# A change to a kernel

A Trainium2 kernel in raw Bass. Each change is traced through the code before it is run; then its result is given, and at the end why.

## The inputs

From the reference program:

~~~python
D_MODEL = 1024
BATCH = 1
SEQ = 512
DEPTH = 1
N_META = 16
RET_HEADS = 4
RET_QK_HEAD = 128
RET_V_HEAD = 256
RET_CHUNK = 128
ROPE_BASE = 10000.0
HY_WIDTH = D_MODEL
HY_SHORT_CONV = 3
HY_EMB_DIM = 33
HY_FILTER_ORDER = 64
HY_FAST_DECAY_PCT = 0.3
HY_SLOW_DECAY_PCT = 1.5
HY_DECAY_TARGET = 1e-2
N_EXPERTS = 16
EC_CAPACITY = 2
D_FF_EXPERT = 2 * D_MODEL
RMS_EPS = 1e-6
RET_QK_W = RET_HEADS * RET_QK_HEAD
RET_V_W = RET_HEADS * RET_V_HEAD
IN_SPLITS = (RET_QK_W, RET_QK_W, RET_V_W, RET_V_W, 3 * HY_WIDTH, D_MODEL, D_MODEL)
IN_PROJ_W = sum(IN_SPLITS)
kernel_name = 'hybrid_retention_hyena_ecmoe_encoder'
_drawn_inputs = setup_inputs
def setup_inputs(seed: int = 0) -> dict:
    key = jax.random.key(seed)
    ks = iter(jax.random.split(key, 40))
    f32 = jnp.float32
    L = DEPTH
    def nrm(shape, scale):
        return jax.random.normal(next(ks), shape, f32) * scale
    hh = jnp.arange(RET_HEADS, dtype=f32)
    decay_base = jnp.log(2.0 ** (5.0 + hh) - 1.0)
    return {
        'x': nrm((BATCH, SEQ, D_MODEL), 1.0),
        'meta_tokens': nrm((N_META, D_MODEL), 1.0),
        'norm1_g': 1.0 + nrm((L, D_MODEL), 0.01),
        'w_in': nrm((L, D_MODEL, IN_PROJ_W), D_MODEL ** -0.5),
        'ret_decay_fwd': decay_base[None] + nrm((L, RET_HEADS), 0.1),
        'ret_decay_bwd': decay_base[None] + nrm((L, RET_HEADS), 0.1),
        'ret_head_norm_g': 1.0 + nrm((L, RET_V_W), 0.01),
        'w_ret_out': nrm((L, RET_V_W, D_MODEL), RET_V_W ** -0.5),
        'hy_conv_w': nrm((L, HY_SHORT_CONV, 3 * HY_WIDTH), HY_SHORT_CONV ** -0.5),
        'hy_conv_b': nrm((L, 3 * HY_WIDTH), 0.01),
        'hy_filt_w1': nrm((L, HY_EMB_DIM, HY_FILTER_ORDER), HY_EMB_DIM ** -0.5),
        'hy_filt_b1': nrm((L, HY_FILTER_ORDER), 0.01),
        'hy_filt_w2': nrm((L, HY_FILTER_ORDER, HY_FILTER_ORDER), HY_FILTER_ORDER ** -0.5),
        'hy_filt_b2': nrm((L, HY_FILTER_ORDER), 0.01),
        'hy_filt_w3': nrm((L, HY_FILTER_ORDER, HY_FILTER_ORDER), HY_FILTER_ORDER ** -0.5),
        'hy_filt_b3': nrm((L, HY_FILTER_ORDER), 0.01),
        'hy_filt_freq': 1.0 + nrm((L, HY_FILTER_ORDER), 0.01),
        'hy_filt_w4': nrm((L, HY_FILTER_ORDER, 2 * HY_WIDTH), 0.1 * HY_FILTER_ORDER ** -0.5),
        'hy_skip': nrm((L, HY_WIDTH), 1.0),
        'w_hy_out': nrm((L, HY_WIDTH, D_MODEL), HY_WIDTH ** -0.5),
        'w_o': nrm((L, D_MODEL, D_MODEL), D_MODEL ** -0.5),
        'norm2_g': 1.0 + nrm((L, D_MODEL), 0.01),
        'w_router': nrm((L, D_MODEL, N_EXPERTS), D_MODEL ** -0.5),
        'w_exp_gate': nrm((L, N_EXPERTS, D_MODEL, D_FF_EXPERT), D_MODEL ** -0.5),
        'w_exp_up': nrm((L, N_EXPERTS, D_MODEL, D_FF_EXPERT), D_MODEL ** -0.5),
        'w_exp_down': nrm((L, N_EXPERTS, D_FF_EXPERT, D_MODEL), D_FF_EXPERT ** -0.5),
        'final_norm_g': 1.0 + nrm((D_MODEL,), 0.01),
    }
def setup_inputs(seed=0):
    import zlib
    import numpy as np
    out = dict(_drawn_inputs(seed))
    spreads = {}
    factors = {'norm1_g': 4.359,
     'ret_head_norm_g': 64.0,
     'hy_conv_b': 5.168,
     'hy_filt_b1': 8.0,
     'hy_filt_b2': 8.0,
     'hy_filt_b3': 8.0,
     'hy_filt_freq': 8.0,
     'norm2_g': 40.832,
     'final_norm_g': 31.413}
    for name, (base, spread) in spreads.items():
        noise = np.random.default_rng([zlib.crc32(name.encode()), seed]).standard_normal(out[name].shape)
        drawn = base * np.exp(spread * noise) if base else spread * noise
        out[name] = __import__('jax').numpy.asarray(drawn.astype(out[name].dtype))
    for name, factor in factors.items():
        out[name] = (out[name] * factor).astype(out[name].dtype)
    return out
~~~

## The kernel

This version passes the check below. Parts that the changes do not touch are left out, as marked.

~~~python
from contextlib import ExitStack
import concourse.bass as bass
from concourse import mybir
F32 = mybir.dt.float32
F16 = mybir.dt.float16
U32 = mybir.dt.uint32
ALU = mybir.AluOpType
ACT = mybir.ActivationFunctionType
AX_X = mybir.AxisListType.X
D, SEQ, NMETA, HEADS, DK, DV = 1024, 512, 16, 4, 128, 256
T = SEQ + NMETA
E, FF = 16, 2048
CAP = 2 * T // E
ROUNDS = -(-CAP // 8)
GR = -(-CAP // 32)
EPS = 1e-6
KD = D // 128
TS = [(0, NMETA)] + [(NMETA + 128 * i, 128) for i in range(SEQ // 128)]
NT = len(TS)
CUT = TS[3][0]
P0 = 512 - CUT
CW = 256
HALF = 512
UW = TS[-1][0] + T
U0 = TS[-1][0]
W_S = 2.0 ** 8
Z_S = 2.0 ** -2
F_S = 2.0 ** 6
G_S = 2.0 ** -8
YA_S = 2.0 ** -4
YB_S = 2.0 ** -6
MIX_S = 2.0 ** -4
MAGIC = 1.5 * 2.0 ** 23
TWO_PI = 6.283185307179586
PI_HI = 6.28125
PI_LO = TWO_PI - PI_HI
PI_IN = 3.1415925
C_G1, C_RG, C_CW, C_CB, C_SK, C_DF, C_DB, C_WR, N_PAR = 0, 8, 16, 88, 112, 120, 124, 128, 256
C_TOK, C_EPS, N_CON = 0, 5, 8
F_W1, F_W2, F_W3, F_B, F_FQ, N_FP = 0, 64, 128, 192, 195, 196
def chunk_list():
    out = []
    for hf in range(2):
        for part in (1, 2, 0):
            out += [("w_in", 3072 + D * part + HALF * hf + CW * c) for c in range(2)]
    out += [("w_in", CW * c) for c in range(4)]
    out += [("w_in", 1024 + CW * c) for c in range(4)]
    out += [("w_in", 2048 + CW * c) for c in range(4)]
    for c in range(4):
        out += [("w_in", 6144 + CW * c), ("w_ret_out", CW * c)]
    for c in range(4):
        out += [("w_in", 7168 + CW * c), ("w_hy_out", CW * c)]
    out += [("w_o", CW * c) for c in range(4)]
    return out
CHUNKS = chunk_list()
NCH = len(CHUNKS)
C_Q, C_V, C_GR, C_A, C_B, C_O = 12, 16, 20, 24, 32, 40
MOE_CH = 12
SLOTS = 6
def job_list():
    jobs = []
    def add(name, sem, count):
        jobs.append((name, sem, count))
# ... lines 64 to 122 left out
JOBS = job_list()
AT = {name: n for n, (name, _, _) in enumerate(JOBS)}
NJ = len(JOBS)
LAST_JOB = []
# ... lines 127 to 143 left out
SEMS = ("consts filt_params dft_fwd dft_inv win tables rows2 h_tok h_again g_rows moe_consts out_stored "
# ... lines 145 to 148 left out
        "dec_exp dec_ln dec_neg mask_arg mask_ready rot_mul rot_a rot_ready v_evac sc_ready sq_ready rms_root rms_inv "
        "silu_ready og_ready yain_prod yain_hi yain_split gate_ready mix_a mix_b mix_sum mix_hi mix_split h_add "
        "rms2_sq rms2_root rms2_inv xn2_ready xt_evac lg_zero logits_in lg_sub lg_exp lg_aff work_in "
        "idx_found xn2_hi xn2_lo cols_in blk_ready idx_row sel_ready xe_done xcur_pad chain "
        "xcur_ready chunk_used st_ready silu_g hid_ready hidt_done hidt_ready ye_act ye_dve scat_done moe_add "
        "fin_sq fin_root fin_inv fin_ready").split()
def build(nc, A, out):
    ctx = ExitStack()
    with ctx:
        base = (nc.sbuf_base + 63) // 64 * 64
        SM, XN, YA, YB = 0, 4096, 4096 + 21120, 4096 + 2 * 21120
        RAW = YB + 16896
        SPL = RAW + 24576
        TOP = SPL + 24576
        END = TOP + SLOTS * 16384
        ctx.enter_context(nc.sbuf_tensor("arena", [128, (END + base - nc.sbuf_base) // 4 + 8], F32))
        def sb(name, shape, dt, off):
            return nc.alloc_sbuf_tensor_at(name, shape, dt, offset=base + off)
        S = {n: ctx.enter_context(nc.semaphore("s_" + n)) for n in SEMS}
        raw_in = [ctx.enter_context(nc.semaphore(f"s_raw_in{i}")) for i in range(3)]
        slot_in = [ctx.enter_context(nc.semaphore(f"s_slot_in{i}")) for i in range(SLOTS)]
        ps_all = ctx.enter_context(nc.psum_tensor("ps_all", [128, 4096], F32))
        par = sb("par", [128, N_PAR], F32, SM)
        con = sb("con", [128, N_CON], F32, SM + 1024)
        ident = sb("ident", [128, 128], F32, SM + 1056)
# ... lines 174 to 194 left out
        st = sb("st", [CAP, SEQ], F32, YB)
        ye = sb("ye", [CAP, D], F32, YB + 2048)
        junk2 = sb("junk2", [128, D], F32, YB + 2048 + 4096)
        hidt = sb("hidt", [128, GR, 4, 128], F32, YB + 2048 + 8192)
        xcur = sb("xcur", [128, KD, 32 * GR], F32, XN)
        sel = sb("sel", [128, NT, CAP], F16, XN + 3072)
        hid = sb("hid", [128, GR, 512], F32, XN + 4096)
        hg = sb("hg", [128, GR, 512], F32, XN + 4096 + 6144)
        raw = [sb(f"raw{i}", [128, KD, CW], F32, RAW + 8192 * i) for i in range(3)]
        wsp = [sb(f"wsp{i}", [128, 2, KD, CW], F16, SPL + 8192 * i) for i in range(3)]
        g2b = sb("g2b", [128, D], F32, RAW)
# ... lines 206 to 210 left out
        xn2p = sb("xn2p", [128, NT, 2, D], F16, SPL)
        work = sb("work", [E, T], F32, SPL + 20480)
        slot = [sb(f"slot{i}", [128, 4096], F32, TOP + 16384 * i) for i in range(SLOTS)]
        upad = [sb(f"upad{i}", [128, T + 2], F32, TOP + 2144 * i) for i in range(2)]
        acc = [sb(f"acc{i}", [128, T], F32, TOP + 4288 + 2112 * i) for i in range(2)]
        zt_c = sb("zt_c", [128, 4, T], F32, TOP + 8512)
        fp_ = sb("filt_sum_parts", [128, NT, 2, HALF], F16, TOP + 16960)
# ... lines 218 to 247 left out
        def pair(n, a=0, b=1024, p=128):
            q = n % 4
            return ps_all[0:p, 1024 * q + a:1024 * q + b]
        def full(n, p0=0, p1=128):
            q = n % 4
            return ps_all[p0:p1, 1024 * q + P0:1024 * q + P0 + T]
        def dram(ap):
            return ap
        w = {k: A[k][0].rearrange("(k p) n -> p k n", p=128) for k in ("w_in", "w_ret_out", "w_hy_out", "w_o")}
        w_gate, w_up, w_down = A["w_exp_gate"][0], A["w_exp_up"][0], A["w_exp_down"][0]
        def moe_src(e, c):
            if c < 8:
                q = c % 4
                m = w_gate if c < 4 else w_up
                return m[e].rearrange("(p k) n -> p k n", k=KD)[:, 2 * q:2 * q + 2, :]
            return w_down[e].rearrange("(j p s) n -> j p s n", j=4, s=4)[c - 8]
        def moe_dst(c):
            s = slot[c % SLOTS][:, :]
            return s.rearrange("p (k n) -> p k n", k=2 if c < 8 else 4)
# ... lines 267 to 271 left out
            def load_chunk(n):
                if n >= 3:
                    sp.wait_ge(S["raw_lo"], n - 2)
                name, c0 = CHUNKS[n]
                sp.dma_start(raw[n % 3][:, :, :], w[name][:, :, c0:c0 + CW]).then_inc(raw_in[n % 3], 16)
            def load_first(c):
                sp.dma_start(moe_dst(c), moe_src(0, c)).then_inc(slot_in[c], 16)
# ... lines 279 to 309 left out
            def load(e, c, used):
                if c != 8:
                    sp.wait_ge(S["chunk_used"], used + 1 if c == 7 else used)
                sp.dma_start(moe_dst(c), moe_src(e, c)).then_inc(slot_in[c % SLOTS], 16)
# ... lines 314 to 360 left out
        def _(act):
# ... lines 362 to 366 left out
            def raw_hi(n):
                if n >= NCH:
                    return
                act.wait_ge(raw_in[n % 3], 16 * (n // 3 + 1))
                if n >= 3:
                    act.wait_ge(S["tile_done"], LAST_JOB[n - 3] + 1)
                nc.scalar.activation(wsp[n % 3][:, 0, :, :], raw[n % 3][:, :, :], ACT.Copy, scale=W_S).then_inc(S["raw_hi"], 1)
# ... lines 374 to 385 left out
            def sine(l):
                act.wait_ge(S["filt_red"], l + 1)
                nc.scalar.activation(hdn[:, :], farg[:, :], ACT.Sin).then_inc(S["sin_ready"], 1)
            def u_evac(u):
                hf, r = divmod(u, 12)
                part, i = divmod(r, 4)
                j = AT[("U", hf, (1, 2, 0).index((1, 2, 0)[part]), i)]
                ct = (8, 16, 0)[part] + 4 * hf + i
                act.wait_ge(S["tile_done"], j + 1)
                if u >= 2:
                    act.wait_ge(S["u_used"], u - 1)
                nc.scalar.activation(upad[u % 2][:, 1:T + 1], full(j), ACT.Copy, scale=1.0 / W_S).then_inc(S["u_evac"], 1)
                nc.scalar.activation(acc[u % 2][:, :], full(j), ACT.Identity, scale=cw[:, ct:ct + 1],
                                     bias=par[:, C_CB + ct:C_CB + ct + 1]).then_inc(S["u_evac"], 1)
# ... lines 400 to 466 left out
            for c in range(4):
                raw_hi(C_GR + 2 + c)
                for j in (2 * c, 2 * c + 1):
# ... lines 470 to 473 left out
                    act.wait_ge(S["yain_prod"], j + 1)
                    nc.scalar.activation(yain[:, j, 0, :], tb[j % 2][:, :], ACT.Copy).then_inc(S["yain_hi"], 1)
            for c in range(4):
                raw_hi(C_A + 2 + 2 * c)
                for j in (2 * c, 2 * c + 1):
                    act.wait_ge(S["tile_done"], AT[("GA", j)] + 1)
                    if j >= 2:
                        act.wait_ge(S["mix_a"], j - 1)
                    nc.scalar.activation(sgt[j % 2][:, :], full(AT[("GA", j)]), ACT.Sigmoid, scale=1.0 / W_S).then_inc(S["gate_ready"], 1)
                raw_hi(C_A + 3 + 2 * c)
            for c in range(4):
                raw_hi(C_B + 2 + 2 * c)
                for j in (2 * c, 2 * c + 1):
# ... lines 487 to 489 left out
                    else:
                        act.wait_ge(S["mix_a"], KD)
                    nc.scalar.activation(sgt[j % 2][:, :], full(AT[("GB", j)]), ACT.Sigmoid, scale=1.0 / W_S).then_inc(S["gate_ready"], 1)
                raw_hi(C_B + 3 + 2 * c)
                for j in (2 * c, 2 * c + 1):
                    act.wait_ge(S["mix_sum"], j + 1)
                    nc.scalar.activation(mixp[:, j, 0, :], tb[j % 2][:, :], ACT.Copy).then_inc(S["mix_hi"], 1)
            raw_hi(C_O + 2)
            raw_hi(C_O + 3)
            for k, (_, p) in enumerate(TS):
# ... lines 500 to 503 left out
                act.wait_ge(S["rms2_sq"], k + 1)
                nc.scalar.activation(root[0:p, k:k + 1], ss[0:p, k:k + 1], ACT.Sqrt, bias=eps[0:p, :], scale=1.0 / D).then_inc(S["rms2_root"], 1)
            for k, (_, p) in enumerate(TS):
                act.wait_ge(S["xn2_ready"], k + 1)
                if k == 0:
                    act.wait_ge(S["tile_done"], AT[("WO", 3, NT - 1)] + 1)
                nc.scalar.activation(xn2p[0:p, k, 0, :], xn2[0:p, k, :], ACT.Copy).then_inc(S["xn2_hi"], 1)
            for j in range(KD):
                act.wait_ge(S["tile_done"], AT[("XT", j)] + 1)
                nc.scalar.activation(xn2t[:, j, :], full(AT[("XT", j)]), ACT.Copy).then_inc(S["xt_evac"], 1)
            act.wait_ge(S["lg_sub"], 1)
            nc.scalar.activation(lgs[:, :, :], lgs[:, :, :], ACT.Exp).then_inc(S["lg_exp"], 1)
            def evac_x(e):
                act.wait_ge(S["xe_done"], e + 1)
                for b in range(2):
                    src = ps_all[:, 3072 + 512 * b:3072 + 512 * b + 4 * CAP].rearrange("p (k c) -> p k c", k=4)
                    nc.scalar.activation(xcur[:, 4 * b:4 * b + 4, 0:CAP], src, ACT.Copy).then_inc(S["xcur_ready"], 1)
            act.wait_ge(S["xcur_pad"], 1)
            evac_x(0)
            def moe(e, last):
                act.wait_ge(S["chunk_used"], e * MOE_CH + 4)
                nc.scalar.activation(hg[:, :, :].rearrange("p g n -> p (g n)"), ps_all[:, 0:512 * GR], ACT.Silu).then_inc(S["silu_g"], 1)
                if not last:
                    act.wait_ge(S["chunk_used"], e * MOE_CH + 8)
                    evac_x(e + 1)
                act.wait_ge(S["hidt_done"], e + 1)
                nc.scalar.activation(hidt[:, :, :, :].rearrange("p g s c -> p (g s c)"), ps_all[:, 0:512 * GR], ACT.Copy).then_inc(S["hidt_ready"], 1)
                act.wait_ge(S["chunk_used"], e * MOE_CH + 12)
                for g in range(GR):
                    r = min(32, CAP - 32 * g)
                    for nq in range(2):
                        nc.scalar.activation(ye[32 * g:32 * g + r, 256 * nq:256 * nq + 256],
                                             ps_all[32 * nq:32 * nq + r, 1536 + 512 * g:1792 + 512 * g], ACT.Copy).then_inc(S["ye_act"], 1)
            with act.Fori(0, E - 1) as e:
                moe(e, False)
            moe(E - 1, True)
            for k in range(1, NT):
                act.wait_ge(S["moe_add"], (E - 1) * 4 + k)
                if k > 1:
                    act.wait_ge(S["fin_sq"], k - 1)
                nc.scalar.activation(junk2[:, :], h[:, k, :], ACT.Square, accum_out=ss[:, k:k + 1]).then_inc(S["fin_sq"], 1)
                act.wait_ge(S["fin_sq"], k)
                nc.scalar.activation(root[:, k:k + 1], ss[:, k:k + 1], ACT.Sqrt, bias=eps, scale=1.0 / D).then_inc(S["fin_root"], 1)
        @block.vector
        def _(dve):
            chain = [0]
            def link(ins):
                chain[0] += 1
                ins.then_inc(S["chain"], 1)
                dve.wait_ge(S["chain"], chain[0])
            def raw_lo(n):
                if n >= NCH:
                    return
                dve.wait_ge(S["raw_hi"], n + 1)
                nc.vector.scalar_tensor_tensor(wsp[n % 3][:, 1, :, :], raw[n % 3][:, :, :], W_S, wsp[n % 3][:, 0, :, :],
                                               ALU.mult, ALU.subtract).then_inc(S["raw_lo"], 1)
            for i in range(2):
                nc.vector.memset(upad[i][:, 0:1], 0.0).then_inc(S["border"], 1)
                nc.vector.memset(upad[i][:, T + 1:T + 2], 0.0).then_inc(S["border"], 1)
            dve.wait_ge(S["consts"], 48)
            nc.vector.tensor_scalar(cw[:, :], par[:, C_CW + 24:C_CW + 48], 1.0 / W_S, None, ALU.mult).then_inc(S["conv_w"], 1)
            link(nc.vector.tensor_scalar(rgs[:, :], par[:, C_RG:C_RG + 8], YA_S, None, ALU.mult))
            dve.wait_ge(S["rms1_root"], 2)
# ... lines 567 to 696 left out
            def og(hh):
                dve.wait_ge(S["rms_root"], hh + 1)
                link(nc.vector.reciprocal(rs[:, hh, :], rs[:, hh, :]))
                for j2 in range(2):
                    c = 2 * hh + j2
                    nc.vector.scalar_tensor_tensor(qk[:, hh + 4 * j2, :], qk[:, hh + 4 * j2, :], rgs[:, c:c + 1], rs[:, hh, :],
                                                   ALU.mult, ALU.mult).then_inc(S["og_ready"], 1)
# ... lines 704 to 738 left out
                    nc.vector.scalar_tensor_tensor(tb[j % 2][:, :], full(AT[("YB", j)]), MIX_S / (W_S * YB_S), sgt[j % 2][:, :],
                                                   ALU.mult, ALU.mult).then_inc(S["mix_b"], 1)
# ... lines 741 to 746 left out
            for c in range(4):
                if c == 1:
                    raw_lo(C_O + 3)
                for k, (_, p) in enumerate(TS):
                    j = AT[("WO", c, k)]
                    hc = h[0:p, k, CW * c:CW * c + CW]
                    dve.wait_ge(S["tile_done"], j + 1)
                    nc.vector.scalar_tensor_tensor(hc, pair(j, 0, CW, p), 1.0 / (W_S * MIX_S), hc, ALU.mult, ALU.add).then_inc(S["h_add"], 1)
            dve.wait_ge(S["g_rows"], 32)
            for k, (_, p) in enumerate(TS):
# ... lines 757 to 761 left out
            for k, (_, p) in enumerate(TS):
                dve.wait_ge(S["xn2_hi"], k + 1)
                nc.vector.tensor_tensor(xn2p[0:p, k, 1, :], xn2[0:p, k, :], xn2p[0:p, k, 0, :], ALU.subtract).then_inc(S["xn2_lo"], 1)
            link(nc.vector.memset(lgs[:, 0, :], 0.0))
            j = AT[("L",)]
# ... lines 767 to 771 left out
            nc.vector.tensor_tensor(lgs[:, :, :], lgs[:, :, :], lmax[:, :].unsqueeze(2).to_broadcast([128, NT, E]),
                                    ALU.subtract).then_inc(S["lg_sub"], 1)
            dve.wait_ge(S["lg_exp"], 1)
            link(nc.vector.tensor_reduce(lsum[:, :], lgs[:, :, :], AX_X, ALU.add))
# ... lines 776 to 782 left out
            for r in range(ROUNDS):
# ... lines 784 to 786 left out
                if r < ROUNDS - 1:
                    link(nc.vector.match_replace(work[:, :], v8, work[:, :], -1.0))
            nc.vector.tensor_copy(idxf[:, :], idxu[:, :]).then_inc(S["idx_found"], 1)
            dve.wait_ge(S["idx_found"], 1)
            dve.wait_ge(S["moe_consts"], 32)
            nc.vector.tensor_tensor(blki[:, :, :], idxf[:, 0:CAP].unsqueeze(1).to_broadcast([E, E, CAP]),
                                    blk[:, :].rearrange("p (e c) -> p e c", e=E), ALU.mult).then_inc(S["blk_ready"], 1)
            dve.wait_ge(S["xt_evac"], KD)
            dve.wait_ge(S["xn2_lo"], NT)
            nc.vector.memset(xcur[:, :, :], 0.0).then_inc(S["xcur_pad"], 1)
            j = AT[("C",)]
            dve.wait_ge(S["tile_done"], j + 1)
            nc.vector.tensor_copy(cols[:, :], pair(j, 0, 2 * E, CAP)).then_inc(S["cols_in"], 1)
            for i in range(2):
                j = AT[("R", i)]
                dve.wait_ge(S["tile_done"], j + 1)
                nc.vector.tensor_copy(idxb[:, T * i:T * i + T], full(j)).then_inc(S["idx_row"], 1)
            dve.wait_ge(S["cols_in"], 1)
            dve.wait_ge(S["idx_row"], 2)
            def select(e):
                for k, (_, p) in enumerate(TS):
                    nc.vector.tensor_scalar(sel[0:p, k, :], idxb[0:p, bass.ds(e * CAP, CAP)], con[0:p, C_TOK + k:C_TOK + k + 1], None,
                                            ALU.is_equal).then_inc(S["sel_ready"], 1)
            select(0)
            def moe(e, last):
                if not isinstance(e, int) or e:
                    dve.wait_ge(S["scat_done"], e * 4)
                nc.vector.tensor_scalar(st[:, :], iota[0:CAP, NMETA:T], cols[:, bass.ds(e, 1)], cols[:, bass.ds(e + E, 1)],
                                        ALU.is_equal, ALU.mult).then_inc(S["st_ready"], 1)
                if not last:
                    dve.wait_ge(S["xe_done"], e + 1)
                    select(e + 1)
                dve.wait_ge(S["silu_g"], e + 1)
                dve.wait_ge(S["chunk_used"], e * MOE_CH + 8)
                nc.vector.tensor_tensor(hid[:, :, :].rearrange("p g n -> p (g n)"), ps_all[:, 512 * GR:1024 * GR],
                                        hg[:, :, :].rearrange("p g n -> p (g n)"), ALU.mult).then_inc(S["hid_ready"], 1)
                dve.wait_ge(S["chunk_used"], e * MOE_CH + 12)
                for g in range(GR):
                    r = min(32, CAP - 32 * g)
                    for nq in range(2, 4):
                        nc.vector.tensor_copy(ye[32 * g:32 * g + r, 256 * nq:256 * nq + 256],
                                              ps_all[32 * nq:32 * nq + r, 1536 + 512 * g:1792 + 512 * g]).then_inc(S["ye_dve"], 1)
                for k in range(1, NT):
                    dve.wait_ge(S["scat_done"], e * 4 + k)
                    b = (3072, 0)[k % 2]
                    nc.vector.tensor_tensor(h[:, k, :], ps_all[:, b:b + D], h[:, k, :], ALU.add).then_inc(S["moe_add"], 1)
            with dve.Fori(0, E - 1) as e:
                moe(e, False)
            moe(E - 1, True)
            for k in range(1, NT):
# ... lines 837 to 841 left out
        def _(pe):
            def begin(name):
                n = AT[name]
                if n >= 4:
                    _, sem, count = JOBS[n - 4]
                    pe.wait_ge(S[sem], count)
                return n
            def end(ins):
                ins.then_inc(S["tile_done"], 1)
            def wide(n, p, terms):
                for i, (l, r) in enumerate(terms):
                    for a, b, c in ((0, CUT, P0), (CUT, T, 512)):
                        last = nc.tensor.matmul(pair(n, c, c + b - a, p), l, r[:, a:b],
                                                start=i == 0, stop=i == len(terms) - 1)
                return last
            def three(l, r):
                return [(l[0], r[0]), (l[0], r[1]), (l[1], r[0])]
            def project(n, c, i, src):
                ws = wsp[c % 3]
                terms = []
                for k in range(KD):
                    terms += three([ws[:, q, k, 128 * i:128 * i + 128] for q in range(2)], [src[:, k, q, :] for q in range(2)])
                return wide(n, 128, terms)
            def tokens(n, c, k, src):
                s0, p = TS[k]
                ws = wsp[c % 3]
                i = 0
                for kk in range(KD):
                    for l, r in three([src[:, kk, q, s0:s0 + p] for q in range(2)], [ws[:, q, kk, :] for q in range(2)]):
                        last = nc.tensor.matmul(pair(n, 0, CW, p), l, r, start=i == 0, stop=i == 3 * KD - 1)
                        i += 1
                return last
            def chunk(c):
                pe.wait_ge(S["raw_lo"], c + 1)
                pe.wait_ge(S["raw_hi"], c + 1)
            def filt(l):
                if l == 0:
                    pe.wait_ge(S["filt_params"], 48)
                    n = begin(("H", 0))
                    end(wide(n, 64, [(fpar[0:33, F_W1:F_W1 + 64], feat[:, :])]))
                else:
                    pe.wait_ge(S["sin_ready"], l)
                    n = begin(("H", l))
                    f = (F_W1, F_W2, F_W3)[l]
                    end(wide(n, 64, [(fpar[:, f:f + 64], hdn[:, :])]))
# ... lines 887 to 916 left out
                    def spectrum(n, f, srcs):
                        f0, fp = TS[f]
                        for a in range(2):
                            i = 0
                            for k, (s0, p) in enumerate(TS):
                                for l, r in three([dft_f[0:p, k, 2 * a + q, f0:f0 + fp] for q in range(2)],
                                                  [srcs[a][0:p, k, q, :] for q in range(2)]):
                                    last = nc.tensor.matmul(pair(n, 512 * a, 512 * a + 512, fp), l, r, start=i == 0, stop=i == 3 * NT - 1)
                                    i += 1
                        return last
# ... lines 927 to 1028 left out
            n = begin(("C",))
            pe.wait_ge(S["idx_found"], 1)
            for a, src in enumerate((idxf, vals)):
                last = nc.tensor.transpose(pair(n, E * a, E * a + E, CAP), src[:, 0:CAP], ident[0:E, 0:E])
            end(last)
            pe.wait_ge(S["blk_ready"], 1)
            flat = blki[:, :, :].rearrange("p e c -> p (e c)")
            for i in range(2):
                n = begin(("R", i))
                end(wide(n, 128, [(ones[0:E, :], flat[:, T * i:T * i + T])]))
            pe.wait_ge(S["idx_row"], 2)
            def gather(e):
                pe.wait_ge(S["sel_ready"], (e + 1) * NT)
                for kk in range(KD):
                    c = 3072 + 512 * (kk // 4) + CAP * (kk % 4)
                    for k, (_, p) in enumerate(TS):
                        for q in range(2):
                            last = nc.tensor.matmul(ps_all[:, c:c + CAP], xn2p[0:p, k, q, kk:kk + KD * 127 + 1:KD], sel[0:p, k, :],
                                                    start=k == 0 and q == 0, stop=k == NT - 1 and q == 1)
                last.then_inc(S["xe_done"], 1)
            pe.wait_ge(S["xn2_lo"], NT)
            pe.wait_ge(S["xn2_hi"], NT)
            gather(0)
            def moe(e, last_one):
                later = not isinstance(e, int) or e
                pe.wait_ge(S["xcur_ready"], e * 2 + 2)
                if later:
                    pe.wait_ge(S["moe_add"], e * 4)
                for c in range(MOE_CH):
                    if c == 4 and later:
                        pe.wait_ge(S["ye_act"], e * 2 * GR)
                        pe.wait_ge(S["ye_dve"], e * 2 * GR)
                    if c == 8:
                        if not last_one:
                            gather(e + 1)
                        pe.wait_ge(S["hid_ready"], e + 1)
                        for g in range(GR):
                            for s in range(4):
                                last = nc.tensor.transpose(ps_all[:, 512 * g + 128 * s:512 * g + 128 * s + 128],
                                                           hid[:, g, s:s + 4 * 127 + 1:4], ident[:, :])
                        last.then_inc(S["hidt_done"], 1)
                        pe.wait_ge(S["hidt_ready"], e + 1)
                    pe.wait_ge(slot_in[c % SLOTS], e * 32 + 16 * (c // SLOTS + 1))
                    ws = moe_dst(c)
                    if c < 8:
                        for kk in range(2):
                            k = 2 * (c % 4) + kk
                            for g in range(GR):
                                b = 512 * (GR * (c // 4) + g)
                                for j in range(4):
                                    last = nc.tensor.matmul(ps_all[32 * j:32 * j + 32, b:b + 512], xcur[:, k, 32 * g:32 * g + 32],
                                                            ws[:, kk, 512 * j:512 * j + 512], start=k == 0, stop=k == KD - 1)
                    else:
                        j = c - 8
                        for s in range(4):
                            for g in range(GR):
                                b = 1536 + 512 * g
                                for nq in range(4):
                                    last = nc.tensor.matmul(ps_all[32 * nq:32 * nq + 32, b:b + 256], hidt[:, g, s, 32 * j:32 * j + 32],
                                                            ws[:, s, 256 * nq:256 * nq + 256], start=j == 0 and s == 0, stop=j == 3 and s == 3)
                    last.then_inc(S["chunk_used"], 1)
                pe.wait_ge(S["ye_act"], e * 2 * GR + 2 * GR)
                pe.wait_ge(S["ye_dve"], e * 2 * GR + 2 * GR)
                pe.wait_ge(S["st_ready"], e + 1)
                if not last_one:
                    pe.wait_ge(S["xcur_ready"], e * 2 + 4)
                for k in range(1, NT):
                    b = (3072, 0)[k % 2]
                    if k > 2:
                        pe.wait_ge(S["moe_add"], e * 4 + k - 2)
                    for n in range(2):
                        last = nc.tensor.matmul(ps_all[:, b + 512 * n:b + 512 * n + 512], st[:, 128 * (k - 1):128 * k],
                                                ye[:, 512 * n:512 * n + 512], start=True, stop=True)
                    last.then_inc(S["scat_done"], 1)
            moe(0, False)
            with pe.Fori(1, E - 1) as e:
# ... lines 1105 to 1109 left out
    def tiles(a):
        o = np.zeros((128, NT) + a.shape[1:], a.dtype)
        for k, (s0, p) in enumerate(TS):
            o[:p, k] = a[s0:s0 + p]
        return o
# ... lines 1115 to 1118 left out
        hi = a.astype(np.float16)
# ... lines 1120 to 1149 left out
def kernel(**inputs):
# ... lines 1151 to 1155 left out
    def by_feature(x):
        return x.reshape(-1, 128).T
# ... lines 1158 to 1164 left out
    w1 = np.zeros((64, 64), f32)
# ... lines 1166 to 1174 left out
    for n, x in arrays.items():
        x = np.ascontiguousarray(x)
        feeds[f"in_{n}"] = x
        aps[n] = nc.dram_tensor(f"in_{n}", x.shape, mb.dt.from_np(x.dtype), kind="ExternalInput").ap()
    out = nc.dram_tensor("out", (1, SEQ, D), F32, kind="ExternalOutput").ap()
# ... lines 1180 to 1183 left out
~~~

## The check

Each version is built for the chip and then run in the instruction-level simulator with its race detector on. The run must end, and the outputs must be finite and agree with the reference within bounds. A version can fail by a data race, a semaphore race, a deadlock, NaN or inf, wrong values, a read of memory that it has not written, or a refusal by the build. The simulator fills memory that was never written with NaN and refuses most reads of bytes that still belong to an earlier tile.

## Change 1, to the kernel above

~~~diff
--- before.py
+++ after.py
@@ -3,6 +3,7 @@
 from concourse import mybir
 F32 = mybir.dt.float32
 F16 = mybir.dt.float16
+BF16 = mybir.dt.bfloat16
 U32 = mybir.dt.uint32
 ALU = mybir.AluOpType
 ACT = mybir.ActivationFunctionType
@@ -12,7 +13,6 @@
 E, FF = 16, 2048
 CAP = 2 * T // E
 ROUNDS = -(-CAP // 8)
-GR = -(-CAP // 32)
 EPS = 1e-6
 KD = D // 128
 TS = [(0, NMETA)] + [(NMETA + 128 * i, 128) for i in range(SEQ // 128)]
@@ -30,6 +30,7 @@
 YA_S = 2.0 ** -4
 YB_S = 2.0 ** -6
 MIX_S = 2.0 ** -4
+HID_S = 2.0 ** -6
 MAGIC = 1.5 * 2.0 ** 23
 TWO_PI = 6.283185307179586
 PI_HI = 6.28125
@@ -55,6 +56,7 @@
 CHUNKS = chunk_list()
 NCH = len(CHUNKS)
 C_Q, C_V, C_GR, C_A, C_B, C_O = 12, 16, 20, 24, 32, 40
+AHEAD = 3
 MOE_CH = 12
 SLOTS = 6
 def job_list():
@@ -149,8 +151,8 @@
         "dec_exp dec_ln dec_neg mask_arg mask_ready rot_mul rot_a rot_ready v_evac sc_ready sq_ready rms_root rms_inv "
         "silu_ready og_ready yain_prod yain_hi yain_split gate_ready mix_a mix_b mix_sum mix_hi mix_split h_add "
         "rms2_sq rms2_root rms2_inv xn2_ready xt_evac lg_zero logits_in lg_sub lg_exp lg_aff work_in "
-        "idx_found xn2_hi xn2_lo cols_in blk_ready idx_row sel_ready xe_done xcur_pad chain "
-        "xcur_ready chunk_used st_ready silu_g hid_ready hidt_done hidt_ready ye_act ye_dve scat_done moe_add "
+        "idx_found xn2_hi xn2_lo cols_in blk_ready idx_row sel_ready xe_done chain w_scaled w_split xcur_hi xcur_lo "
+        "chunk_used st_ready silu_g hid_ready hidt_done hidt_hi hidt_lo ye_ready scat_done moe_add "
         "fin_sq fin_root fin_inv fin_ready").split()
 def build(nc, A, out):
     ctx = ExitStack()
@@ -195,11 +197,11 @@
         st = sb("st", [CAP, SEQ], F32, YB)
         ye = sb("ye", [CAP, D], F32, YB + 2048)
         junk2 = sb("junk2", [128, D], F32, YB + 2048 + 4096)
-        hidt = sb("hidt", [128, GR, 4, 128], F32, YB + 2048 + 8192)
-        xcur = sb("xcur", [128, KD, 32 * GR], F32, XN)
+        hidt = sb("hidt", [128, 2, 16, CAP], F16, YB + 2048 + 8192)
+        xcur = sb("xcur", [128, 2, KD, CAP], F16, XN)
         sel = sb("sel", [128, NT, CAP], F16, XN + 3072)
-        hid = sb("hid", [128, GR, 512], F32, XN + 4096)
-        hg = sb("hg", [128, GR, 512], F32, XN + 4096 + 6144)
+        hid = sb("hid", [CAP, FF], F32, XN + 4096)
+        hg = sb("hg", [CAP, FF], F32, XN + 4096 + 8192)
         raw = [sb(f"raw{i}", [128, KD, CW], F32, RAW + 8192 * i) for i in range(3)]
         wsp = [sb(f"wsp{i}", [128, 2, KD, CW], F16, SPL + 8192 * i) for i in range(3)]
         g2b = sb("g2b", [128, D], F32, RAW)
@@ -211,6 +213,8 @@
         xn2p = sb("xn2p", [128, NT, 2, D], F16, SPL)
         work = sb("work", [E, T], F32, SPL + 20480)
         slot = [sb(f"slot{i}", [128, 4096], F32, TOP + 16384 * i) for i in range(SLOTS)]
+        slot_hi = [t[:, :].bitcast(BF16).rearrange("p (n w) -> p n w", w=2)[:, :, 1] for t in slot]
+        slot_lo = [t[:, :].bitcast(F16).rearrange("p (n w) -> p n w", w=2)[:, :, 0] for t in slot]
         upad = [sb(f"upad{i}", [128, T + 2], F32, TOP + 2144 * i) for i in range(2)]
         acc = [sb(f"acc{i}", [128, T], F32, TOP + 4288 + 2112 * i) for i in range(2)]
         zt_c = sb("zt_c", [128, 4, T], F32, TOP + 8512)
@@ -516,24 +520,39 @@
             def evac_x(e):
                 act.wait_ge(S["xe_done"], e + 1)
                 for b in range(2):
-                    src = ps_all[:, 3072 + 512 * b:3072 + 512 * b + 4 * CAP].rearrange("p (k c) -> p k c", k=4)
-                    nc.scalar.activation(xcur[:, 4 * b:4 * b + 4, 0:CAP], src, ACT.Copy).then_inc(S["xcur_ready"], 1)
-            act.wait_ge(S["xcur_pad"], 1)
+                    src = ps_all[:, 512 * b:512 * b + 4 * CAP].rearrange("p (k c) -> p k c", k=4)
+                    nc.scalar.activation(xcur[:, 0, 4 * b:4 * b + 4, :], src, ACT.Copy).then_inc(S["xcur_hi"], 1)
+            def scale(e, c):
+                act.wait_ge(slot_in[c % SLOTS], e * 32 + 16 * (c // SLOTS + 1))
+                nc.scalar.activation(slot[c % SLOTS][:, :], slot[c % SLOTS][:, :], ACT.Copy, scale=W_S).then_inc(S["w_scaled"], 1)
+            act.wait_ge(S["xn2_lo"], NT)
             evac_x(0)
+            for c in range(AHEAD):
+                scale(0, c)
             def moe(e, last):
+                for c in range(AHEAD, 7):
+                    scale(e, c)
                 act.wait_ge(S["chunk_used"], e * MOE_CH + 4)
-                nc.scalar.activation(hg[:, :, :].rearrange("p g n -> p (g n)"), ps_all[:, 0:512 * GR], ACT.Silu).then_inc(S["silu_g"], 1)
+                nc.scalar.activation(hg[:, :], ps_all[0:CAP, 0:FF], ACT.Silu, scale=1.0 / W_S).then_inc(S["silu_g"], 1)
+                for c in range(7, 10):
+                    scale(e, c)
                 if not last:
                     act.wait_ge(S["chunk_used"], e * MOE_CH + 8)
                     evac_x(e + 1)
-                act.wait_ge(S["hidt_done"], e + 1)
-                nc.scalar.activation(hidt[:, :, :, :].rearrange("p g s c -> p (g s c)"), ps_all[:, 0:512 * GR], ACT.Copy).then_inc(S["hidt_ready"], 1)
+                for b in range(3):
+                    t0, t1 = 7 * b, min(16, 7 * b + 7)
+                    act.wait_ge(S["hidt_done"], e * 3 + b + 1)
+                    nc.scalar.activation(hidt[:, 0, t0:t1, :].rearrange("p t c -> p (t c)"),
+                                         ps_all[:, 1024 + 512 * b:1024 + 512 * b + CAP * (t1 - t0)], ACT.Copy, scale=HID_S).then_inc(S["hidt_hi"], 1)
+                scale(e, 10)
+                scale(e, 11)
+                if not last:
+                    scale(e + 1, 0)
                 act.wait_ge(S["chunk_used"], e * MOE_CH + 12)
-                for g in range(GR):
-                    r = min(32, CAP - 32 * g)
-                    for nq in range(2):
-                        nc.scalar.activation(ye[32 * g:32 * g + r, 256 * nq:256 * nq + 256],
-                                             ps_all[32 * nq:32 * nq + r, 1536 + 512 * g:1792 + 512 * g], ACT.Copy).then_inc(S["ye_act"], 1)
+                nc.scalar.activation(ye[:, :], ps_all[0:CAP, 2560:3584], ACT.Copy, scale=1.0 / (W_S * HID_S)).then_inc(S["ye_ready"], 1)
+                if not last:
+                    for c in range(1, AHEAD):
+                        scale(e + 1, c)
             with act.Fori(0, E - 1) as e:
                 moe(e, False)
             moe(E - 1, True)
@@ -792,8 +811,6 @@
             nc.vector.tensor_tensor(blki[:, :, :], idxf[:, 0:CAP].unsqueeze(1).to_broadcast([E, E, CAP]),
                                     blk[:, :].rearrange("p (e c) -> p e c", e=E), ALU.mult).then_inc(S["blk_ready"], 1)
             dve.wait_ge(S["xt_evac"], KD)
-            dve.wait_ge(S["xn2_lo"], NT)
-            nc.vector.memset(xcur[:, :, :], 0.0).then_inc(S["xcur_pad"], 1)
             j = AT[("C",)]
             dve.wait_ge(S["tile_done"], j + 1)
             nc.vector.tensor_copy(cols[:, :], pair(j, 0, 2 * E, CAP)).then_inc(S["cols_in"], 1)
@@ -808,28 +825,51 @@
                     nc.vector.tensor_scalar(sel[0:p, k, :], idxb[0:p, bass.ds(e * CAP, CAP)], con[0:p, C_TOK + k:C_TOK + k + 1], None,
                                             ALU.is_equal).then_inc(S["sel_ready"], 1)
             select(0)
+            def split_x(e):
+                for b in range(2):
+                    dve.wait_ge(S["xcur_hi"], e * 2 + b + 1)
+                    src = ps_all[:, 512 * b:512 * b + 4 * CAP].rearrange("p (k c) -> p k c", k=4)
+                    nc.vector.tensor_tensor(xcur[:, 1, 4 * b:4 * b + 4, :], src, xcur[:, 0, 4 * b:4 * b + 4, :], ALU.subtract).then_inc(S["xcur_lo"], 1)
+            def split_w(e, c):
+                i = c % SLOTS
+                dve.wait_ge(S["w_scaled"], e * MOE_CH + c + 1)
+                nc.vector.tensor_tensor(slot_lo[i], slot[i][:, :], slot_hi[i], ALU.subtract).then_inc(S["w_split"], 1)
+            split_x(0)
+            for c in range(AHEAD):
+                split_w(0, c)
             def moe(e, last):
-                if not isinstance(e, int) or e:
-                    dve.wait_ge(S["scat_done"], e * 4)
                 nc.vector.tensor_scalar(st[:, :], iota[0:CAP, NMETA:T], cols[:, bass.ds(e, 1)], cols[:, bass.ds(e + E, 1)],
                                         ALU.is_equal, ALU.mult).then_inc(S["st_ready"], 1)
                 if not last:
                     dve.wait_ge(S["xe_done"], e + 1)
                     select(e + 1)
+                for c in range(AHEAD, 10):
+                    split_w(e, c)
                 dve.wait_ge(S["silu_g"], e + 1)
                 dve.wait_ge(S["chunk_used"], e * MOE_CH + 8)
-                nc.vector.tensor_tensor(hid[:, :, :].rearrange("p g n -> p (g n)"), ps_all[:, 512 * GR:1024 * GR],
-                                        hg[:, :, :].rearrange("p g n -> p (g n)"), ALU.mult).then_inc(S["hid_ready"], 1)
-                dve.wait_ge(S["chunk_used"], e * MOE_CH + 12)
-                for g in range(GR):
-                    r = min(32, CAP - 32 * g)
-                    for nq in range(2, 4):
-                        nc.vector.tensor_copy(ye[32 * g:32 * g + r, 256 * nq:256 * nq + 256],
-                                              ps_all[32 * nq:32 * nq + r, 1536 + 512 * g:1792 + 512 * g]).then_inc(S["ye_dve"], 1)
+                for b in range(2):
+                    w0, w1 = 1024 * b, 1024 * b + 1024
+                    nc.vector.scalar_tensor_tensor(hid[:, w0:w1], ps_all[0:CAP, 2048 + w0:2048 + w1], 1.0 / W_S, hg[:, w0:w1],
+                                                   ALU.mult, ALU.mult).then_inc(S["hid_ready"], 1)
+                if not last:
+                    split_x(e + 1)
+                for b in range(3):
+                    t0, t1 = 7 * b, min(16, 7 * b + 7)
+                    dve.wait_ge(S["hidt_hi"], e * 3 + b + 1)
+                    nc.vector.scalar_tensor_tensor(hidt[:, 1, t0:t1, :].rearrange("p t c -> p (t c)"),
+                                                   ps_all[:, 1024 + 512 * b:1024 + 512 * b + CAP * (t1 - t0)], HID_S,
+                                                   hidt[:, 0, t0:t1, :].rearrange("p t c -> p (t c)"), ALU.mult, ALU.subtract).then_inc(S["hidt_lo"], 1)
+                split_w(e, 10)
+                split_w(e, 11)
+                if not last:
+                    split_w(e + 1, 0)
                 for k in range(1, NT):
                     dve.wait_ge(S["scat_done"], e * 4 + k)
-                    b = (3072, 0)[k % 2]
+                    b = (1024, 0)[k % 2]
                     nc.vector.tensor_tensor(h[:, k, :], ps_all[:, b:b + D], h[:, k, :], ALU.add).then_inc(S["moe_add"], 1)
+                if not last:
+                    for c in range(1, AHEAD):
+                        split_w(e + 1, c)
             with dve.Fori(0, E - 1) as e:
                 moe(e, False)
             moe(E - 1, True)
@@ -1040,7 +1080,7 @@
             def gather(e):
                 pe.wait_ge(S["sel_ready"], (e + 1) * NT)
                 for kk in range(KD):
-                    c = 3072 + 512 * (kk // 4) + CAP * (kk % 4)
+                    c = 512 * (kk // 4) + CAP * (kk % 4)
                     for k, (_, p) in enumerate(TS):
                         for q in range(2):
                             last = nc.tensor.matmul(ps_all[:, c:c + CAP], xn2p[0:p, k, q, kk:kk + KD * 127 + 1:KD], sel[0:p, k, :],
@@ -1049,51 +1089,60 @@
             pe.wait_ge(S["xn2_lo"], NT)
             pe.wait_ge(S["xn2_hi"], NT)
             gather(0)
+            def three_w(dst, l, w0, n, i, first, last):
+                hi, lo = slot_hi[i][:, w0:w0 + n], slot_lo[i][:, w0:w0 + n]
+                nc.tensor.matmul(dst, l[0], hi, start=first, stop=False)
+                nc.tensor.matmul(dst, l[0], lo, start=False, stop=False)
+                return nc.tensor.matmul(dst, l[1], hi, start=False, stop=last)
             def moe(e, last_one):
                 later = not isinstance(e, int) or e
-                pe.wait_ge(S["xcur_ready"], e * 2 + 2)
+                pe.wait_ge(S["xcur_lo"], e * 2 + 2)
+                pe.wait_ge(S["xcur_hi"], e * 2 + 2)
                 if later:
                     pe.wait_ge(S["moe_add"], e * 4)
                 for c in range(MOE_CH):
+                    i = c % SLOTS
                     if c == 4 and later:
-                        pe.wait_ge(S["ye_act"], e * 2 * GR)
-                        pe.wait_ge(S["ye_dve"], e * 2 * GR)
+                        pe.wait_ge(S["ye_ready"], e)
                     if c == 8:
                         if not last_one:
+                            pe.wait_ge(S["silu_g"], e + 1)
                             gather(e + 1)
-                        pe.wait_ge(S["hid_ready"], e + 1)
-                        for g in range(GR):
-                            for s in range(4):
-                                last = nc.tensor.transpose(ps_all[:, 512 * g + 128 * s:512 * g + 128 * s + 128],
-                                                           hid[:, g, s:s + 4 * 127 + 1:4], ident[:, :])
-                        last.then_inc(S["hidt_done"], 1)
-                        pe.wait_ge(S["hidt_ready"], e + 1)
-                    pe.wait_ge(slot_in[c % SLOTS], e * 32 + 16 * (c // SLOTS + 1))
-                    ws = moe_dst(c)
+                        for b in range(3):
+                            if b < 2:
+                                pe.wait_ge(S["silu_g"], e + 1)
+                                if b == 0:
+                                    pe.wait_ge(S["hid_ready"], e * 2 + 1)
+                                else:
+                                    pe.wait_ge(S["hid_ready"], e * 2 + 2)
+                            for t in range(7 * b, min(16, 7 * b + 7)):
+                                j, s = divmod(t, 4)
+                                dst = 1024 + 512 * b + CAP * (t - 7 * b)
+                                last = nc.tensor.transpose(ps_all[:, dst:dst + CAP], hid[:, 512 * j + s:512 * j + s + 4 * 127 + 1:4], ident[0:CAP, 0:CAP])
+                            last.then_inc(S["hidt_done"], 1)
+                        pe.wait_ge(S["hidt_hi"], e * 3 + 3)
+                        pe.wait_ge(S["hidt_lo"], e * 3 + 3)
+                    pe.wait_ge(S["w_split"], e * MOE_CH + c + 1)
                     if c < 8:
                         for kk in range(2):
                             k = 2 * (c % 4) + kk
-                            for g in range(GR):
-                                b = 512 * (GR * (c // 4) + g)
-                                for j in range(4):
-                                    last = nc.tensor.matmul(ps_all[32 * j:32 * j + 32, b:b + 512], xcur[:, k, 32 * g:32 * g + 32],
-                                                            ws[:, kk, 512 * j:512 * j + 512], start=k == 0, stop=k == KD - 1)
+                            l = [xcur[:, q, k, :] for q in range(2)]
+                            for j in range(4):
+                                b = 2048 * (c // 4) + 512 * j
+                                last = three_w(ps_all[0:CAP, b:b + 512], l, FF * kk + 512 * j, 512, i, k == 0, k == KD - 1)
                     else:
-                        j = c - 8
                         for s in range(4):
-                            for g in range(GR):
-                                b = 1536 + 512 * g
-                                for nq in range(4):
-                                    last = nc.tensor.matmul(ps_all[32 * nq:32 * nq + 32, b:b + 256], hidt[:, g, s, 32 * j:32 * j + 32],
-                                                            ws[:, s, 256 * nq:256 * nq + 256], start=j == 0 and s == 0, stop=j == 3 and s == 3)
+                            t = 4 * (c - 8) + s
+                            l = [hidt[:, q, t, :] for q in range(2)]
+                            for n in range(2):
+                                last = three_w(ps_all[0:CAP, 2560 + 512 * n:3072 + 512 * n], l, D * s + 512 * n, 512, i, t == 0, t == 15)
                     last.then_inc(S["chunk_used"], 1)
-                pe.wait_ge(S["ye_act"], e * 2 * GR + 2 * GR)
-                pe.wait_ge(S["ye_dve"], e * 2 * GR + 2 * GR)
+                pe.wait_ge(S["ye_ready"], e + 1)
                 pe.wait_ge(S["st_ready"], e + 1)
                 if not last_one:
-                    pe.wait_ge(S["xcur_ready"], e * 2 + 4)
+                    pe.wait_ge(S["xcur_lo"], e * 2 + 4)
                 for k in range(1, NT):
-                    b = (3072, 0)[k % 2]
+                    b = (1024, 0)[k % 2]
                     if k > 2:
                         pe.wait_ge(S["moe_add"], e * 4 + k - 2)
                     for n in range(2):
~~~

### Trace

1. Hunks in order.
   - Names: BF16, `HID_S` and `AHEAD = 3` come in, `GR` goes. The semaphores become `w_scaled`, `w_split`, `xcur_hi`, `xcur_lo`, `hidt_hi`, `hidt_lo` and `ye_ready`.
   - Buffers: `hidt` and `xcur` become F16 hi/lo pairs, `hid` and `hg` become [66, 2048], and `slot_hi`/`slot_lo` are 16-bit views of each slot.
   - ACT: `evac_x` reads banks 0-1, and `scale` multiplies slots in place. Silu reads banks 0-3, the hidt copies read banks 2-4, and ye reads banks 5-6.
   - DVE: the `xcur` memset and the `scat_done` wait before `st` go. `split_x`, `split_w`, two hid pieces and the hidt low halves come in. The scatter banks become 0-3.
   - PE: gather goes to banks 0-1, gate to 0-3, up to 4-7, transposes to 2-4, down to 5-6 and scatter to 0-3.

2. Shapes and bytes. CAP = 2*528//16 = 66. `xcur` is 2*8*66*2 = 2112 bytes, below the `sel` offset 3072. `sel` is 660 bytes and ends at 3732, below 4096. `hid` ends at 12288 and `hg` at 20480, inside the 21120 between XN and YA. `hidt` is 2*16*66*2 = 4224 bytes from YB+10240, ending at 14464; the old one ended at 16384. Is anything live in XN+16384..20480, where `hg` newly reaches? Those declarations are partly left out, so the printed lines show no clash.

3. Slot views. A 4-byte word is split by `w=2`, so index 1 is the high half, read as BF16 (the truncated fp32). `split_w` computes slot - hi into the F16 at index 0 of the same word. Each output lies inside the word its own element came from, so the in-place pass harms no other element, and the high half is not written. Both SBUF inputs start at partition 0, so the quadrant hazard of the Trainium skill's VectorE page does not arise. The 2-byte starts satisfy element alignment.

4. PE operands are F16 stationary with F16 or BF16 moving. The Trainium skill states no rule against mixing two 16-bit types. The output is 66 partitions by 512 fp32, one bank. Each bank holds one group: gate bank 0 starts at k=0 on its first product, has `start=False` on the other two, and stops at k=7. No second start falls in an open group. The gather groups in a bank run one after another, and each finishes before the next clears bits.

5. Indexing. For c=1, kk=1, k=3, the weight offset is 2048+512j, matching `moe_dst` with k=2; the row is p*8+3, and gather's slice from 3 with step 8 gives the same feature. Down, c=9, s=2: t=6, and the transpose took hid columns 512+2+4p. The `(j p s)` row is 512+4p+2, and the weight offset is 1024*2+512n. Transposes t=0..6 fill 462 columns of bank 2, 7..13 of bank 3, and 14..15 use 132 of bank 4. They match.

6. Scales. Silu undoes 256, the hid pieces undo 256, hidt multiplies by 1/64, and ye divides by 256/64. xn2 has rms near 41, so its hi parts stay far below the F16 maximum. Products near 1700 rms, with peaks of tens of thousands, become hundreds after 1/64. Weights near 8 leave a remainder below about 0.1, kept to 11 bits. The dropped lo*lo is around 2^-19 relative. This is no source of inf or of a large error.

7. Is `st` overwritten while scatter still reads it? In trip e-1 DVE waits `scat_done` for (e-1)*4+4 = 4e before its last add. That is exactly the removed count, so the removed wait was redundant.

8. Prologue. `evac_x(0)` overwrites xn2 bytes. ACT waits `xn2_lo` 5 and had waited for every XT job, so the DVE and PE readers are finished. `select(0)` writes `sel` over the same area after `xt_evac`. DVE's own xn2 reads precede several self-waits (`chain`, `idx_found`) on its strict FIFO. The zero memset only served the padding columns 66..95, which no longer exist; `evac_x` fills all 66. `gather(0)` uses banks 0-1: PE has waited `sel_ready` 5, which DVE raises after reading C, R0 and R1.

9. `w_scaled` order on ACT: 0,1,2 | 3..6 | 7,8,9 | 10,11, next 0 | next 1,2. DVE: 0..2 | 3..9 | 10,11, next 0 | next 1,2. Both agree with e*12+c+1. At e=0, c=3 the value is 4; at e=7, c=10 it is 95; at e=15, c=11 it is 192.

10. Does anything deadlock? ACT `scale(e,6)` precedes silu and needs only slot 0 reloaded. The printed rule has the load wait `chunk_used`, and chunk 0's split was done before the trip. `scale(e,8)` needs chunk 2 used and `scale(e,9)` chunk 3, both before PE needs up. DVE reaches hid after split 9, which needs no hid. PE at c=8 needs `silu_g` and `sel_ready` (e+2)*5, already issued by `select(e+1)`. Then `split_x` needs `xcur_hi`, which follows gather, and PE's transposes wait on neither. Splits 10 and 11 follow hidt on both engines; chunks 8 and 9 are already split. Next-0 needs chunk 6 used. Next-1 and next-2 need chunks 7 and 8, and ACT does them after waiting for 12e+12. No cycle appears.

11. Slot reuse. PE no longer waits `slot_in`, but `w_split` follows `w_scaled`, which follows ACT's `slot_in` wait at e*32+16 or +32. The reload waits for `chunk_used`, behind both. c=8 has no wait of its own; c=7 waits one more, provided 7 is issued first. The calls are left out.

12. Banks within a trip. Silu reads 0-3 while PE writes 4-7. Gather into 0-1 waits `silu_g`. Transposes into 2 and 3 are also behind it, and bank 4 (b=2) comes after `hid_ready` 2e+2 was waited at b=1. ACT reads bank 2 while PE writes 3, and DVE takes each bank after `hidt_hi`. `split_x` b=0 reads bank 0 while ACT reads 1. Down, into 5-6, waits `hidt_lo` 3e+3, and hid's reads are finished. Scatter k=1 into 0-1 waits `xcur_lo` 2e+4, k=2 into 2-3 is behind hidt, and k=3 waits `moe_add` 4e+1. Next gate waits `moe_add` 4(e+1), and up waits `ye_ready` e+1. At e=15 there is no gather, and banks 0-1 were freed by silu.

13. SBUF reuse. `xcur` is rewritten after `chunk_used` 12e+8, the last up matmul. Scatter of e-1 finished with `ye` before chunk 12 of e. `hg` is rewritten at 12e+4, after PE had waited the previous `hid_ready`. The first `hidt` write follows `hidt_done`, which in matmul order lies behind the last down matmuls. All are ordered.

14. Weighing. Nothing printed gives a fault. The riskiest new access is the in-place `slot_lo` write under the BF16 view, closed by the `w_scaled` wait before it and `w_split` after it. Residual doubt sits with the mixed 16-bit operands and the unseen users of the upper XN bytes. The forecast is that this version should pass.

Verdict before the run: it passes the check (chance of passing: 80 in 100).

### Result

The version passed the check.

## Why change 1 passed

A near version read memory that it had not written, or went out of bounds:

~~~text
RuntimeError: Attempt to read data for sbuf tensor slot_hi0_101 (id: 59) accessed memory that's potentially conflicting with
  - slot0_95 (line 168, 
~~~

From that version to this one:

~~~diff
--- before.py
+++ after.py
@@ -214,6 +214,6 @@
         work = sb("work", [E, T], F32, SPL + 20480)
         slot = [sb(f"slot{i}", [128, 4096], F32, TOP + 16384 * i) for i in range(SLOTS)]
-        slot_hi = [sb(f"slot_hi{i}", [128, 4096, 2], BF16, TOP + 16384 * i) for i in range(SLOTS)]
-        slot_lo = [sb(f"slot_lo{i}", [128, 4096, 2], F16, TOP + 16384 * i) for i in range(SLOTS)]
+        slot_hi = [t[:, :].bitcast(BF16).rearrange("p (n w) -> p n w", w=2)[:, :, 1] for t in slot]
+        slot_lo = [t[:, :].bitcast(F16).rearrange("p (n w) -> p n w", w=2)[:, :, 0] for t in slot]
         upad = [sb(f"upad{i}", [128, T + 2], F32, TOP + 2144 * i) for i in range(2)]
         acc = [sb(f"acc{i}", [128, T], F32, TOP + 4288 + 2112 * i) for i in range(2)]
@@ -834,5 +834,5 @@
                 i = c % SLOTS
                 dve.wait_ge(S["w_scaled"], e * MOE_CH + c + 1)
-                nc.vector.tensor_tensor(slot_lo[i][:, :, 0], slot[i][:, :], slot_hi[i][:, :, 1], ALU.subtract).then_inc(S["w_split"], 1)
+                nc.vector.tensor_tensor(slot_lo[i], slot[i][:, :], slot_hi[i], ALU.subtract).then_inc(S["w_split"], 1)
             split_x(0)
             for c in range(AHEAD):
@@ -1091,5 +1091,5 @@
             gather(0)
             def three_w(dst, l, w0, n, i, first, last):
-                hi, lo = slot_hi[i][:, w0:w0 + n, 1], slot_lo[i][:, w0:w0 + n, 0]
+                hi, lo = slot_hi[i][:, w0:w0 + n], slot_lo[i][:, w0:w0 + n]
                 nc.tensor.matmul(dst, l[0], hi, start=first, stop=False)
                 nc.tensor.matmul(dst, l[0], lo, start=False, stop=False)
~~~

The riskiest place is the weight slot, which is now read in three forms: as fp32, as a BF16 high half and as an F16 low half. The DMA and ACT's `scale` write it as `slot[i]`. This version derives the other forms from that tensor with `t[:, :].bitcast(BF16)` and `t[:, :].bitcast(F16)`, so the reads of `slot_hi` are reads of `slot` bytes that were written.

The near version allocated `slot_hi{i}` and `slot_lo{i}` with `sb(...)` at the same offset. Its run stopped on a read of `slot_hi0_101` that conflicts with `slot0_95`. The rule comes from that message: the simulator refuses most reads, under one allocation, of bytes last written under another that overlaps it. Likely the reader was the first `split_w`.

The values hold because each low half is written inside the word its element came from, and the BF16 half is left alone. Order holds through `S["w_scaled"]` before the subtraction and `pe.wait_ge(S["w_split"], e * MOE_CH + c + 1)` before the matmuls.

The PSUM moves are also ordered. Gather into banks 0-1 waits `silu_g`, and down into 5-6 follows both `hid_ready` counts. Scatter into 0-1 waits `xcur_lo` at 2e+4. The removed `scat_done` wait at 4e repeats the one before the last add of the previous trip.

The trace in hindsight. The forecast was right. Steps 3 and 14 picked the right access, the in-place split of a slot. They closed it by word layout and by `w_scaled`/`w_split`, but never asked under which tensor the halves are read, which is what the near run failed on. Steps 7, 9, 12 and 13 closed the ordering risks, and their counts recompute: 4e, 95, 192, 2e+4. No printed step on order or layout is false; step 6's product figure of 1700 rms is 41 squared and leaves out that silu nearly zeroes negative gates, so about 1200 is nearer, which does not change its conclusion.

The pass settles, for the simulator, the mixed F16/BF16 operands of step 4 and the upper XN bytes of step 2. Steps 2 and 11 rested partly on left-out declarations and `load` calls, and step 10's reload counts on those same calls. Behaviour on a chip was not run.

To carry over. When a raw kernel starts reading a buffer in another dtype, check that the new name is a bitcast view of the tensor that was written, and not a second allocation at the same offset; then check the waits around the in-place write.
